# Normed weight jobs: the number of plain fp32 chunks and the step of the layernorm-affine semaphore

A Trainium2 kernel in raw Bass, reviewed for correctness before it was run.

## The reference

~~~python
import math
import jax, jax.numpy as jnp
from jax import lax
import numpy as np
D_MODEL = 2048
BATCH = 1
SEQ = 256
DEPTH = 2
N_A_LAYERS = DEPTH // 2
N_B_LAYERS = DEPTH - N_A_LAYERS
RWKV_HEAD = 64
RWKV_HEADS = D_MODEL // RWKV_HEAD
D_DECAY_LORA = max(32, int(round(1.8 * D_MODEL ** 0.5 / 32)) * 32)
D_AAA_LORA = max(32, int(round(1.8 * D_MODEL ** 0.5 / 32)) * 32)
D_GATE_LORA = max(32, int(round(0.6 * D_MODEL ** 0.8 / 32)) * 32)
GN_EPS = 64e-5
MOBA_HEAD_DIM = 128
MOBA_HEADS = D_MODEL // MOBA_HEAD_DIM
MOBA_BLOCK = 256
MOBA_TOPK = 3
MOBA_Q_CHUNK = 32
NEG = -1e30
D_FF = ((8 * D_MODEL // 3 + 255) // 256) * 256
ALPHA = (2 * DEPTH) ** 0.25
BETA = (8 * DEPTH) ** -0.25
LN_EPS = 1e-5
kernel_name = "yoco_rwkv7_moba_deepnorm"
def _layernorm(x, w, b):
    xf = x.astype(jnp.float32)
    mu = jnp.mean(xf, axis=-1, keepdims=True)
    var = jnp.mean(jnp.square(xf - mu), axis=-1, keepdims=True)
    y = (xf - mu) * lax.rsqrt(var + LN_EPS)
    return (y * w + b).astype(x.dtype)
def _swiglu(x, w_gate, w_up, w_down):
    return (jax.nn.silu(x @ w_gate) * (x @ w_up)) @ w_down
def _rwkv7_step(state, inp):
    r_t, w_t, k_t, v_t, a_t, b_t = inp
    sa = jnp.einsum('bhij,bhj->bhi', state, a_t)
    state = (state * w_t[:, :, None, :]
             + sa[..., None] * b_t[:, :, None, :]
             + v_t[..., None] * k_t[:, :, None, :])
    y = jnp.einsum('bhij,bhj->bhi', state, r_t)
    return state, y
def _rwkv7_scan(r, w, k, v, a, b):
    B, S, H, N = r.shape
    seq = tuple(jnp.moveaxis(t.astype(jnp.float32), 1, 0) for t in (r, w, k, v, a, b))
    state0 = jnp.zeros((B, H, N, N), jnp.float32)
    _, y = lax.scan(_rwkv7_step, state0, seq)
    return jnp.moveaxis(y, 0, 1)
def _rwkv7_time_mix(x, mix, w_r, w_k, w_v, w_o, w0, w1, w2, a0, a1, a2,
                    g1, g2, k_k, k_a, r_k, lnx_w, lnx_b):
    B, S, C = x.shape
    H, N = RWKV_HEADS, RWKV_HEAD
    x_prev = jnp.pad(x, ((0, 0), (1, 0), (0, 0)))[:, :-1]
    xx = x_prev - x
    xr = x + xx * mix[0]
    xw = x + xx * mix[1]
    xk = x + xx * mix[2]
    xv = x + xx * mix[3]
    xa = x + xx * mix[4]
    xg = x + xx * mix[5]
    r = xr @ w_r
    k = xk @ w_k
    v = xv @ w_v
    w_log = -jax.nn.softplus(-(w0 + jnp.tanh(xw @ w1) @ w2)) - 0.5
    decay = jnp.exp(-jnp.exp(w_log.astype(jnp.float32)))
    a = jax.nn.sigmoid(a0 + (xa @ a1) @ a2)
    g = jax.nn.sigmoid(xg @ g1) @ g2
    kk = (k * k_k).astype(jnp.float32).reshape(B, S, H, N)
    kk = kk / jnp.maximum(jnp.sqrt(jnp.sum(kk * kk, axis=-1, keepdims=True)), 1e-12)
    k = k * (1.0 + (a - 1.0) * k_a)
    rh = r.reshape(B, S, H, N).astype(jnp.float32)
    kh = k.reshape(B, S, H, N).astype(jnp.float32)
    vh = v.reshape(B, S, H, N).astype(jnp.float32)
    ah = a.reshape(B, S, H, N).astype(jnp.float32)
    y = _rwkv7_scan(rh, decay.reshape(B, S, H, N), kh, vh, -kk, kk * ah)
    mu = jnp.mean(y, axis=-1, keepdims=True)
    var = jnp.mean(jnp.square(y - mu), axis=-1, keepdims=True)
    yn = ((y - mu) * lax.rsqrt(var + GN_EPS)).reshape(B, S, C) * lnx_w + lnx_b
    bonus = (jnp.sum(rh * kh * r_k, axis=-1, keepdims=True) * vh).reshape(B, S, C)
    return ((yn + bonus).astype(x.dtype) * g) @ w_o
def _shared_kv(h, kv_w_k, kv_w_v):
    B, S, C = h.shape
    H, Dh, BLK = MOBA_HEADS, MOBA_HEAD_DIM, MOBA_BLOCK
    n_blocks = -(-S // BLK)
    pad = n_blocks * BLK - S
    k = (h @ kv_w_k).reshape(B, S, H, Dh).transpose(0, 2, 1, 3)
    v = (h @ kv_w_v).reshape(B, S, H, Dh).transpose(0, 2, 1, 3)
    k_pad = jnp.pad(k, ((0, 0), (0, 0), (0, pad), (0, 0)))
    v_pad = jnp.pad(v, ((0, 0), (0, 0), (0, pad), (0, 0)))
    k_mean = jnp.mean(k_pad.reshape(B, H, n_blocks, BLK, Dh).astype(jnp.float32),
                      axis=3).astype(h.dtype)
    return k_pad, v_pad, k_mean
def _moba_attention(x, w_q, w_o, k_pad, v_pad, k_mean):
    B, S, C = x.shape
    H, Dh, BLK, QC = MOBA_HEADS, MOBA_HEAD_DIM, MOBA_BLOCK, MOBA_Q_CHUNK
    n_blocks = k_pad.shape[2] // BLK
    top_k = max(1, min(MOBA_TOPK, n_blocks - 1))
    scale = Dh ** -0.5
    q = (x @ w_q).reshape(B, S, H, Dh).transpose(0, 2, 1, 3)
    k_blocks = k_pad.reshape(B, H, n_blocks, BLK, Dh)
    v_blocks = v_pad.reshape(B, H, n_blocks, BLK, Dh)
    b_ix = jnp.arange(B)[:, None, None, None]
    h_ix = jnp.arange(H)[None, :, None, None]
    def chunk(c):
        t0 = c * QC
        blk = t0 // BLK
        q_c = lax.dynamic_slice_in_dim(q, t0, QC, axis=2)
        gate = jnp.einsum('bhqd,bhnd->bhqn', q_c, k_mean).astype(jnp.float32)
        gate = jnp.where(jnp.arange(n_blocks) < blk, gate, NEG)
        _, sel = lax.top_k(gate, top_k)
        sel_valid = sel < blk
        k_sel = k_blocks[b_ix, h_ix, sel]
        v_sel = v_blocks[b_ix, h_ix, sel]
        s_sel = jnp.einsum('bhqd,bhqnkd->bhqnk', q_c, k_sel).astype(jnp.float32) * scale
        s_sel = jnp.where(sel_valid[..., None], s_sel, NEG).reshape(B, H, QC, top_k * BLK)
        k_own = lax.dynamic_slice_in_dim(k_pad, blk * BLK, BLK, axis=2)
        v_own = lax.dynamic_slice_in_dim(v_pad, blk * BLK, BLK, axis=2)
        s_own = jnp.einsum('bhqd,bhkd->bhqk', q_c, k_own).astype(jnp.float32) * scale
        q_pos = t0 + jnp.arange(QC)
        k_pos = blk * BLK + jnp.arange(BLK)
        s_own = jnp.where(k_pos[None, :] <= q_pos[:, None], s_own, NEG)
        p = jax.nn.softmax(jnp.concatenate([s_sel, s_own], axis=-1), axis=-1).astype(x.dtype)
        p_sel = p[..., :top_k * BLK].reshape(B, H, QC, top_k, BLK)
        p_own = p[..., top_k * BLK:]
        return (jnp.einsum('bhqnk,bhqnkd->bhqd', p_sel, v_sel)
                + jnp.einsum('bhqk,bhkd->bhqd', p_own, v_own))
    out = lax.map(chunk, jnp.arange(S // QC))
    out = out.transpose(1, 0, 3, 2, 4).reshape(B, S, H * Dh)
    return out @ w_o
def setup_inputs(seed: int = 0) -> dict:
    key = jax.random.key(seed)
    ks = iter(jax.random.split(key, 40))
    f32 = jnp.float32
    D, F, H, N = D_MODEL, D_FF, RWKV_HEADS, RWKV_HEAD
    A, Bn = N_A_LAYERS, N_B_LAYERS
    HD = MOBA_HEADS * MOBA_HEAD_DIM
    def dense(shape, fan_in, scale=1.0):
        return jax.random.normal(next(ks), shape, f32) * (scale * fan_in ** -0.5)
    def noise(shape, s):
        return jax.random.normal(next(ks), shape, f32) * s
    ratio = jnp.arange(D, dtype=f32) / (D - 1)
    w0_base = -6.0 + 5.0 * ratio ** 0.85 + 0.5
    return {
        "x": jax.random.normal(next(ks), (BATCH, SEQ, D), f32),
        "a_mix": jax.random.uniform(next(ks), (A, 6, D), f32, 0.1, 0.9),
        "a_w_r": dense((A, D, D), D),
        "a_w_k": dense((A, D, D), D),
        "a_w_v": dense((A, D, D), D),
        "a_w_o": dense((A, D, D), D, BETA),
        "a_w0": w0_base[None, :] + noise((A, D), 0.1),
        "a_w1": dense((A, D, D_DECAY_LORA), D, 0.1),
        "a_w2": dense((A, D_DECAY_LORA, D), D_DECAY_LORA, 0.1),
        "a_a0": noise((A, D), 0.1),
        "a_a1": dense((A, D, D_AAA_LORA), D, 0.1),
        "a_a2": dense((A, D_AAA_LORA, D), D_AAA_LORA, 0.1),
        "a_g1": dense((A, D, D_GATE_LORA), D),
        "a_g2": dense((A, D_GATE_LORA, D), D_GATE_LORA),
        "a_k_k": 0.85 + noise((A, D), 0.02),
        "a_k_a": 1.0 + noise((A, D), 0.02),
        "a_r_k": -0.04 + noise((A, H, N), 0.02),
        "a_lnx_w": 1.0 + noise((A, D), 0.02),
        "a_lnx_b": noise((A, D), 0.02),
        "kv_w_k": dense((D, HD), D),
        "kv_w_v": dense((D, HD), D),
        "b_w_q": dense((Bn, D, HD), D),
        "b_w_o": dense((Bn, HD, D), HD, BETA),
        "ffn_w_gate": dense((DEPTH, D, F), D),
        "ffn_w_up": dense((DEPTH, D, F), D),
        "ffn_w_down": dense((DEPTH, F, D), F, BETA),
        "ln1_w": 1.0 + noise((DEPTH, D), 0.02),
        "ln1_b": noise((DEPTH, D), 0.02),
        "ln2_w": 1.0 + noise((DEPTH, D), 0.02),
        "ln2_b": noise((DEPTH, D), 0.02),
    }
def reference(x, a_mix, a_w_r, a_w_k, a_w_v, a_w_o, a_w0, a_w1, a_w2, a_a0, a_a1, a_a2,
              a_g1, a_g2, a_k_k, a_k_a, a_r_k, a_lnx_w, a_lnx_b, kv_w_k, kv_w_v,
              b_w_q, b_w_o, ffn_w_gate, ffn_w_up, ffn_w_down, ln1_w, ln1_b, ln2_w, ln2_b):
    h = x
    k_pad = v_pad = k_mean = None
    for layer in range(DEPTH):
        if layer < N_A_LAYERS:
            i = layer
            mixed = _rwkv7_time_mix(h, a_mix[i], a_w_r[i], a_w_k[i], a_w_v[i], a_w_o[i],
                                    a_w0[i], a_w1[i], a_w2[i], a_a0[i], a_a1[i], a_a2[i],
                                    a_g1[i], a_g2[i], a_k_k[i], a_k_a[i], a_r_k[i],
                                    a_lnx_w[i], a_lnx_b[i])
        else:
            j = layer - N_A_LAYERS
            mixed = _moba_attention(h, b_w_q[j], b_w_o[j], k_pad, v_pad, k_mean)
        h = _layernorm(ALPHA * h + mixed, ln1_w[layer], ln1_b[layer])
        h = _layernorm(ALPHA * h + _swiglu(h, ffn_w_gate[layer], ffn_w_up[layer], ffn_w_down[layer]),
                       ln2_w[layer], ln2_b[layer])
        if layer == N_A_LAYERS - 1:
            k_pad, v_pad, k_mean = _shared_kv(h, kv_w_k, kv_w_v)
    return h
_drawn_inputs = setup_inputs
def setup_inputs(seed=0):
    import zlib
    import numpy as np
    out = dict(_drawn_inputs(seed))
    spreads = {}
    factors = {'a_w1': 8.0,
     'a_w2': 8.0,
     'a_a0': 5.771,
     'a_a1': 8.0,
     'a_a2': 8.0,
     'a_k_k': 8.0,
     'a_k_a': 8.0,
     'a_r_k': 7.811,
     'a_lnx_w': 8.0,
     'a_lnx_b': 8.0}
    for name, (base, spread) in spreads.items():
        noise = np.random.default_rng([zlib.crc32(name.encode()), seed]).standard_normal(out[name].shape)
        drawn = base * np.exp(spread * noise) if base else spread * noise
        out[name] = __import__('jax').numpy.asarray(drawn.astype(out[name].dtype))
    for name, factor in factors.items():
        out[name] = (out[name] * factor).astype(out[name].dtype)
    return out
~~~

## The kernel before

This version passed the check below.

Parts that the change does not touch are left out, as marked.

~~~python
from contextlib import ExitStack
import numpy as np
import concourse.bass as bass
from concourse import mybir
F32 = mybir.dt.float32
F32R = mybir.dt.float32r
ALU = mybir.AluOpType
ACT = mybir.ActivationFunctionType
AX = mybir.AxisListType
P = 128
D = 2048
T = 256
TT = T // P
KT = D // P
NB = 512
NJ = D // NB
FF = 5632
FT = FF // P
FB = FF // NB
KC = 2
RING = 4
PLAIN = 3
SOLID = 2
FK = 4
FU = FK * 2
CJ = KT // KC
CF = FT // KC
LR = 96
LG = 256
HD = 64
CHUNK = 64
PAIRS = D // P
GROUPS = PAIRS // 2
EARLY = GROUPS // 2
LATE = GROUPS - EARLY
TURNS = [("value", 4), ("value", 5), ("gate", 0), ("gate", 1), ("value", 6), ("value", 7)] + [("gate", g) for g in range(2, GROUPS)]
UNITS = {"value": KT * TT, "gate": 2 * TT}
SOME = {"sums": 2, "state1": 1, "inner3": 1, "outer3": 1, "outer4": 2, "inner5": 3, "outer5": 4}
FILL = (
    {"inner1": 3, "outer1": 2, "inner2": 2, "state1": 3, "inner3": 2, "outer3": 3, "outer4": 2, "inner5": 3, "outer5": 4},
    SOME,
    {"sums": 2, "state1": 1, "inner3": 1, "outer3": 1, "outer4": 1, "inner5": 4, "outer5": 4},
    SOME,
    SOME,
    {"sums": 2, "state1": 1, "inner3": 1, "outer3": 3, "outer4": 2, "inner5": 3, "outer5": 4},
    {"sums": 4, "state1": 4, "inner3": 2, "outer3": 3, "outer4": 4, "inner5": 3, "outer5": 4},
    {"inner1": 4, "sums": 2, "state1": 2, "inner3": 4, "outer3": 2, "inner4": 2, "outer4": 2, "inner5": 2},
)
WHOLE = 4
ZOUT = [(0, ch) for ch in range(WHOLE, 7)] + [(1, ch) for ch in range(7)] + [(0, 7), (1, 7)]
ZMADE = {4: 1, 5: 2, 6: 3, 0: 4, 1: 5, 2: 6, 3: 7, 7: 8}
STEPS = 8
KEPT = 4
OUT = [(0, ch) for ch in range(5)] + [(1, 0), (0, 5)] + [(1, ch) for ch in range(1, 6)] + [(0, 6), (0, 7), (1, 6), (1, 7)]
LEVELS = 6
RING2 = KT // 2
LORA_BANKS = (4, 2, 6)
XPIECES = (0, 2, 4, 6, 8, 12, 16)
NX = len(XPIECES) - 1
PIECES = (0, 2, 4, 8, 12, 16)
NP = len(PIECES) - 1
HEADS = 16
DEPTH = 2
ALPHA = float((2 * DEPTH) ** 0.25)
LN_EPS = 1e-5
GN_EPS = 64e-5
NEG = -1e30
SCALE = float(P) ** -0.5
DECAY = float(np.exp(-0.5))
C_ID, C_TI, C_IND, C_I64, C_LM, C_AR, C_CAP = np.cumsum(
    [0, P, P, 2, CHUNK, LEVELS * CHUNK, 2 * CHUNK]).tolist()
C_END = C_CAP + 3 * P
def constants():
    i = np.arange(P)
    s, t = i[:, None], i[None, :]
    same = s // CHUNK == t // CHUNK
    c = np.zeros((P, C_END), np.float32)
    c[:, C_ID:C_ID + P] = s == t
    c[:, C_TI:C_TI + P] = np.where(same & (s <= t), -DECAY, 0)
    c[:, C_IND:C_IND + 2] = np.where(s // CHUNK == np.arange(2)[None, :], -DECAY, 0)
    s, t = i[:, None] % CHUNK, np.arange(CHUNK)[None, :]
    c[:, C_I64:C_I64 + CHUNK] = s == t
    for l in range(LEVELS):
        m = 2 ** l
        a, b = (s, t) if l else (t, s)
        c[:, C_LM + l * CHUNK:C_LM + (l + 1) * CHUNK] = (s == t) | ((a // (2 * m) == b // (2 * m)) & (a // m % 2 == 1) & (b // m % 2 == 0))
# ... lines 87 to 94 left out
PH = {}
_c = _j = 0
for _name, _jobs, _per in (("proj", 10, CJ), ("wo", NJ, CJ), ("up0", 2 * FB, CJ), ("down0", NJ, CF), ("kvq", 12, CJ),
                           ("ao", NJ, CJ), ("up1", 2 * FB, CJ), ("down1", NJ, CF)):
    assert _c % RING == 0 and _j % 2 == 0
    PH[_name] = (_c, _j)
    _c += _jobs * _per - (WHOLE if _name == "wo" else 0)
    _j += _jobs
CHUNKS = _c
LANDED = {PH[n][0] + RING + e: e for n in ("up0", "kvq", "up1") for e in range(PLAIN)}
class Count:
    def __init__(self, sem):
        self.sem, self.base, self.n = sem, 0, 0
    def up(self, ins):
        ins.then_inc(self.sem, 1)
        self.n += 1
    def now(self, back=0):
# ... lines 112 to 119 left out
def trunk(nc, x, rows, rwkv_rows, lora, w, consts, ln_rows, y):
    with ExitStack() as ctx:
        def sem(name):
            return ctx.enter_context(nc.semaphore(name))
        def sb(name, shape, dt=F32, stack=ctx):
            return stack.enter_context(nc.sbuf_tensor(name, shape, dt))
# ... lines 126 to 156 left out
        ps = ctx.enter_context(nc.psum_tensor("ps", [P, 8, NB], F32))
# ... lines 158 to 164 left out
        KB = 256
        K_ = carve(big, 0, TT, D)
        L_ = carve(big, 16 * KB, TT, D)
# ... lines 168 to 171 left out
        R_ = carve(big, 40 * KB, TT, D)
        KN_ = carve(big, 56 * KB, TT, D)
        A_ = carve(big, 72 * KB, TT, D)
        xT = carve(big, 88 * KB, KT, T + 1)
        V_ = carve(big, 88 * KB, TT, D)
        xxT = carve(big, 104 * KB + KB // 2, KT, T)
        LK = big[:, 16 * KB:96 * KB].rearrange("p (n x) -> p n x", n=2)
# ... lines 179 to 201 left out
        G = [tmp(place, 8 * 4 * CHUNK).rearrange("p (l x t n h c) -> p l x t n h c", l=2, x=2, t=TT, n=2, h=2) for place in ("rec2", "a2t")]
        RI = [tmp(place, 2, 4, 3, CHUNK) for place in ("rec2", "a2t")]
        XT = [tmp(place, 2, 4 * CHUNK) for place in ("rec2", "a2t")]
        X, Z, XS = tmp("rec2", 2, 4 * CHUNK), tmp("rec2", 2, 4 * CHUNK), tmp("rec2", 4 * CHUNK)
        BK = tmp("rec2", 2, 2, TT, P)
        UHW = tmp("a2t", 2, 4, 2, CHUNK)
        MQ = tmp("a2t", 2, 3, P)
        S = tmp("a2t", 2, 3, CHUNK)
        PC = carve(pad_ring, 0, 3, 2, 4)
# ... lines 211 to 213 left out
        E = carve(big, 36 * KB, 2, TT, 2 * P)
        BH = (A_, K_)
# ... lines 216 to 219 left out
        H = carve(common, 0, TT, D)
# ... lines 221 to 224 left out
        wb_last = carve(a2t, 0, 2, D)
        land = carve(big, 88 * KB, PLAIN, KC, NB)
        spare = alo.rearrange("p (s k m) t -> p s k (m t)", s=RING, k=KC)
        done = carve(held, 0, TT, D)
# ... lines 229 to 235 left out
        QKT = [carve(big, (100 + 4 * n) * KB, 2, 4 * P) for n in range(2)]
        Sm = [carve(big, (108 + 3 * n) * KB, 2, 3 * P) for n in range(2)]
        PT = [carve(big, (114 + 3 * n) * KB, 2, 3 * P) for n in range(2)]
# ... lines 239 to 275 left out
        var_set, root_set, half_set = (sem(n) for n in ("var_set", "root_set", "half_set"))
        xhat_done, ln_tr, ln_aff, ln_hi, h_done = (sem(n) for n in ("xhat_done", "ln_tr", "ln_aff", "ln_hi", "h_done"))
        h_tr, hhi_done, hlo_done = (sem(n) for n in ("h_tr", "hhi_done", "hlo_done"))
        qk_tr, qkt_set, s_made, nm_set, p_set, p_normed, pt_made, pt_set, o_made, o_kept, ohi_set, olo_set, s_read = (
# ... lines 280 to 283 left out
        def _(sp):
# ... lines 285 to 303 left out
            def stream_next(c0, m, cs):
                for ch in range(CJ):
                    rows = m[ch * KC * P:(ch + 1) * KC * P, cs]
                    if ch < PLAIN:
                        sp.wait_ge(chunk_used, c0 - CJ + ch + 1)
                        sp.wait_ge(raw_landed[ch], ((c0 + ch) // RING) * 16)
# ... lines 310 to 386 left out
        def _(pool):
# ... lines 388 to 422 left out
            pstep = Count(pool_step)
            def then(k, ins):
                pstep.up(ins)
                wait_aside(k, pool_step, pstep.now())
            def naturals(g):
# ... lines 428 to 508 left out
        def _(pe):
# ... lines 510 to 609 left out
            for n in range(2 * NJ):
                if n % 2 == 0 and n < 4:
                    pe.wait_ge(lora1_copied, 2 + n)
                if n >= 3:
# ... lines 614 to 682 left out
            def inner(g, l):
                if l == 1 and g:
                    pe.wait_ge(ixt_set, 5 * g)
                pe.wait_ge(ix_set, 5 * g + l)
                quarters(lambda j, h, t, a, u, v: mm(ps[v, a, half(j)], G[g % 2][u, a, 0, t, 0, h], X[u, a, half(j)],
                                                     start=True, stop=True)).then_inc(iz_made, 1)
            def outer(g, l):
                if l == 1:
                    pe.wait_ge(moved, g + 1)
                else:
                    pe.wait_ge(ixt_set, 5 * g + l - 1)
                if l == 4 and g + 1 < GROUPS:
                    pe.wait_ge(pc_set, g + 2)
                pe.wait_ge(iz_set, 5 * g + l)
# ... lines 697 to 705 left out
            def chunks_of(g, a):
                q = lq[a]
                pe.wait_ge(q["uhw_set"], g + 1)
                if a == 0 and g + 2 < GROUPS:
                    pe.wait_ge(cum_read, g + 3)
                bank, own = (A_of(a), B_of(a)), G[g % 2]
# ... lines 712 to 742 left out
            def state(g, c, aside=None):
# ... lines 744 to 749 left out
                for a in (1, 0):
# ... lines 751 to 764 left out
                    last.then_inc(q["s_made"], 1)
                    if a and aside:
                        aside()
            turn = [0, 0]
            def fill(n):
                for _ in range(n):
                    now, i = turn
                    kind, g = TURNS[now]
                    if i == 0 and now:
                        before = [k for k, _ in TURNS[:now]]
                        pe.wait_ge({"value": fill_copied, "gate": gate_kept}[before[-1]], before.count(before[-1]))
# ... lines 776 to 805 left out
            def out_parts(n):
                for _ in range(n):
                    g, k2, t = part[0] // 4, part[0] // 2 % 2, part[0] % 2
                    if part[0] % 4 == 0:
                        pe.wait_ge(fill_landed[g], 16 * (LATE * KT // FK // RING + 1))
                        pe.wait_ge(zt_kept, g + 1)
                    last = mm(ps[:, t, :], zf[:, KC * g + k2, t * P:(t + 1) * P], raw[:, g, k2, :], start=(g == 0 and k2 == 0), stop=False)
                    if part[0] % 4 == 3:
                        last.then_inc(w_used, 1)
                    part[0] += 1
            def slot(s):
# ... lines 817 to 819 left out
                inner(s, 1)
                if old and more:
                    decays(s + 1)
                if not more:
# ... lines 824 to 880 left out
                if n == 0:
                    pe.wait_ge(lora2_copied, 2 * NJ)
                job(c + CJ, j // 2, 1, KT, ahi, alo)
                if n < 2:
                    jobs(c + 2 * CJ, j + 2, NJ - 2, KT, ahi, alo)
            for b in range(2):
                pe.wait_ge(bank_free[b], 6)
            transposes_of(0)
            fill(6)
            for a in range(2):
                products(0, a)
            fill(7)
            values(0)
            fill(7)
            decays(1)
            for s in range(GROUPS):
                slot(s)
            pe.wait_ge(zt_kept, 1)
            z_turned(3, 4)
            pe.wait_ge(zt_kept, 3)
            solutions(GROUPS - 1)
            out_parts(2)
            z_turned(4, 2)
            pe.wait_ge(zt_kept, 4)
            for a in (1, 0):
                chunks_of(GROUPS - 1, a)
            out_parts(2)
            state(GROUPS - 1, 1, lambda: out_parts(1))
            pe.wait_ge(gate_kept, GROUPS)
            z_turned(5, 3)
            out_parts(1)
            state(GROUPS - 1, 2)
            out_parts(2)
            state(GROUPS - 1, 3)
            out_parts(4)
            for q in lq:
                pe.wait_ge(q["y_set"], GROUPS)
            z_turned(6, 6)
            out_parts(4)
            c, j = PH["wo"]
            def z_chunk(e):
                b, ch = ZOUT[e]
                if ch == 0:
                    pe.wait_ge(bank_free[b], j // 2 + 1)
                pe.wait_ge(z_tr_done, ZMADE[ch])
                pe.wait_ge(split_done, c + e + 1)
                for k2 in range(KC):
                    k = ch * KC + k2
                    for t in range(TT):
                        o, tok, s = ps[:, 2 * b + t, :], slice(t * P, (t + 1) * P), e % RING
                        mm(o, ahi[:, k, tok], whi[:, s, k2, :], start=(b == 1 and k == 0), stop=False)
                        mm(o, ahi[:, k, tok], wlo[:, s, k2, :], start=False, stop=False)
                        last = mm(o, alo[:, k, tok], whi[:, s, k2, :], start=False, stop=(k == KT - 1))
                last.then_inc(chunk_used, 1)
            for e in range(len(ZOUT)):
                z_chunk(e)
                if e == 8:
                    z_turned(GROUPS - 1, 5)
            last_two(c + len(ZOUT), j + 2, KT, ahi, alo)
            def normed_job(n, name):
                c, j = PH[name]
                def turned(t, b):
                    pe.wait_ge(xhat_done, (n * TT + t) * NJ + b + 1)
                    if t:
                        pe.wait_ge(ln_aff, n * TT * NJ + b + 1)
                    for k2 in range(4):
                        k = 4 * b + k2
                        last = tr(ps[:, 4 + b, k2 * P:(k2 + 1) * P], Zn[:, t, k * P:(k + 1) * P], ident[:])
                    last.then_inc(ln_tr, 1)
                def plain(t, ch):
                    tok = slice(t * P, (t + 1) * P)
                    pe.wait_ge(ln_aff, (n * TT + t) * NJ + ch // 2 + 1)
                    pe.wait_ge(raw_landed[ch], (c // RING + 1) * 16)
                    for k2 in range(KC):
                        k = ch * KC + k2
                        last = mm(ps[:, t, :], hF[:, k, tok], raw[:, ch, k2, :], start=(k == 0), stop=False)
                    if t:
                        last.then_inc(chunk_used, 1)
                for b in range(NJ):
                    turned(0, b)
                pe.wait_ge(bank_free[0], j // 2 + 1)
                for ch in range(PLAIN):
                    plain(0, ch)
                for b in range(NJ):
                    turned(1, b)
                for ch in range(PLAIN):
                    plain(1, ch)
                for ch in range(PLAIN, CJ):
                    pe.wait_ge(ln_hi, n * CJ + ch - PLAIN + 1)
                    chunk(c, ch, 0, KT, ahi, alo)
                pe.wait_ge(ln_hi, (n + 1) * CJ)
                job(c + CJ, j // 2, 1, KT, ahi, alo)
            def ffn(layer):
                c0, j0 = PH[f"up{layer}"]
                u0 = layer * FB
                def h_transposes(i):
                    pe.wait_ge(bank_free[1], i + (j0 // 2 + 2 - u0))
                    for f in range(4):
                        for t in range(TT):
                            last = tr(ps[:, 4 + f // 2, (f % 2) * T + t * P:(f % 2) * T + (t + 1) * P], gtmp[:, t, f * P:(f + 1) * P], ident[:])
                    last.then_inc(h_tr, 1)
                normed_job(2 * layer, f"up{layer}")
                with pe.Fori(0, FB - 1) as i:
                    job(i * (2 * CJ) + (c0 + 2 * CJ), i + (j0 // 2 + 1), 0, KT, ahi, alo)
                    h_transposes(i + u0)
                    job(i * (2 * CJ) + (c0 + 3 * CJ), i + (j0 // 2 + 1), 1, KT, ahi, alo)
                    pe.wait_ge(hlo_done, i + (u0 + 1))
                c, j = PH[f"down{layer}"]
                pe.wait_ge(hlo_done, u0 + FB - 1)
                pe.wait_ge(bank_free[0], j // 2 + 1)
                for ch in range(CF):
                    if ch == CF - KC:
                        pe.wait_ge(hlo_done, u0 + FB)
                    chunk(c, ch, 0, FT, hThi, hTlo)
                    if ch == 1:
                        h_transposes(u0 + FB - 1)
                job(c + CF, j // 2, 1, FT, hThi, hTlo)
                last_two(c + 2 * CF, j + 2, FT, hThi, hTlo)
            ffn(0)
            normed_job(1, "kvq")
            jobs(PH["kvq"][0] + 2 * CJ, PH["kvq"][1] + 2, 6, KT, ahi, alo)
            c, j = PH["kvq"][0] + 2 * NJ * CJ, PH["kvq"][1] + 2 * NJ
            job(c, j // 2, 0, KT, ahi, alo)
            def heads_tr(i):
                pe.wait_ge(bank_free[i // 2 % 2], (j + i // 2) // 2 + 2)
                if i >= 2:
                    pe.wait_ge(pt_set, i - 1)
                for h in range(2):
                    hs = slice((2 * i + h) * P, (2 * i + h + 1) * P)
                    for n in range(4):
                        last = tr(ps[:, 4 + h, n * P:(n + 1) * P], (Qn, Kn)[n // 2][:, n % 2, hs], ident[:])
                last.then_inc(qk_tr, 1)
            def scores(i):
                pe.wait_ge(qkt_set, i + 1)
                if i >= 2:
                    pe.wait_ge(o_kept if i - 2 < KEPT else olo_set, i - 1)
# ... lines 1017 to 1091 left out
        def _(act):
            A = nc.scalar.activation
            def split_hi(c, u, n):
                for ch in range(n):
                    s = (c + ch if isinstance(c, int) else ch) % RING
                    act.wait_ge(raw_landed[s], ((c + ch) // RING + 1 if isinstance(c, int) else u + ch // RING + 1) * 16)
                    src = raw[:, s]
                    if isinstance(c, int) and c + ch in LANDED:
                        src = land[:, LANDED[c + ch]]
                        act.wait_ge(chunk_used, c + ch - LANDED[c + ch] - RING)
# ... lines 1102 to 1250 left out
            for s in range(GROUPS):
# ... lines 1252 to 1256 left out
                else:
                    outer(s, 1, (lambda: solutions(s - 1, 0)) if s else None)
                if s and more:
                    own_decays(s + 1)
                outer(s, 2)
# ... lines 1262 to 1273 left out
                outer(s, 4)
                if s == 7:
                    for g, bank in ((0, 4), (1, 6), (2, 5)):
                        keep_zt(g, bank)
                if s == 2:
                    keep(5)
                if more:
                    turned(s + 1, 1)
                if s == 6:
                    keep(7)
                if s == 2:
                    keep_gate(0)
                outer(s, 5)
                if more:
                    first(s + 1)
                if s in (2, 6):
                    keep_gate({2: 1, 6: 2}[s])
                if more:
                    for a in (1, 0):
                        value_part(s + 1, a)
                if s:
                    squares(s - 1)
                if s + 2 < GROUPS:
                    decays(s + 2)
            keep_zt(3, 4)
            for a in (1, 0):
                solutions(GROUPS - 1, a)
            keep_gate(GROUPS - 1)
            outputs(GROUPS - 1)
            c = PH["wo"][0]
            def z_hi(g, src):
                k = slice(g * KC, (g + 1) * KC)
                if g >= WHOLE:
                    act.wait_ge(z_tr, g + 1)
                nc.scalar.copy(ahi[:, k], src).then_inc(zhi_done, 1)
            def z_bank(bank):
                return ps[:, bank, :].rearrange("p (k t) -> p k t", k=KC)
            z_hi(4, z_bank(2))
            z_hi(5, z_bank(3))
            split_hi(c, 0, 1)
            split_hi(c + 1, 0, 1)
            squares(GROUPS - 1)
            z_hi(6, z_bank(6))
            split_hi(c + 2, 0, 1)
            for g in range(WHOLE):
                z_hi(g, zf[:, KC * g:KC * (g + 1)])
            split_hi(c + 3, 0, 10)
            z_hi(7, z_bank(5))
            split_hi(c + 13, 0, len(ZOUT) + (NJ - 2) * CJ - 13)
            def quiet_jobs(c0, n, kt):
                per = kt // KC
                with act.Fori(0, n // 2 - 1) as i:
                    split_hi(i * (2 * per) + (c0 + RING), i * (2 * per // RING) + (c0 + RING) // RING, 2 * per)
                c = c0 + (n - 2) * per + RING
                split_hi(c, c // RING, 2 * per - RING)
            def norm_affine(n, c0):
                def affine(t):
                    for b in range(NJ):
                        act.wait_ge(ln_tr, (n * TT + t) * NJ + b + 1)
                        for k2 in range(4):
                            k = 4 * b + k2
                            ins = A(hF[:, k, t * P:(t + 1) * P], ps[:, 4 + b, k2 * P:(k2 + 1) * P], ACT.Identity,
                                    scale=lnT[:, (n * 2) * KT + k:(n * 2) * KT + k + 1],
                                    bias=lnT[:, (n * 2 + 1) * KT + k:(n * 2 + 1) * KT + k + 1])
                            if t == 0 and k < PLAIN:
                                ins.then_inc(hi_done, 1)
                        ins.then_inc(ln_aff, 1)
                affine(0)
                act.wait_ge(raw_landed[PLAIN], (c0 // RING + 1) * 16)
                act.wait_ge(chunk_used, c0 + PLAIN - RING + 1)
                nc.scalar.copy(whi[:, PLAIN], raw[:, PLAIN]).then_inc(hi_done, 1)
                affine(1)
            def held_out():
                act.wait_ge(bank_free[0], (PH["down1"][1] + NJ - 2) // 2 + 2)
                for ch in range(CHUNKS - 2 * RING, CHUNKS):
                    s, late = ch % RING, ch >= CHUNKS - RING
                    act.wait_ge(raw_landed[s], (ch // RING + 1) * 16)
                    if late:
                        act.wait_ge(chunk_used, ch - 2 * RING + 1)
                    nc.scalar.copy(whi[:, s] if late else held_hi[ch - CHUNKS + 2 * RING], raw[:, s]).then_inc(hi_done, 1)
            def ffn(layer):
                c0, _ = PH[f"up{layer}"]
                u0 = layer * FB
                def hidden_hi(i, f0):
                    act.wait_ge(h_tr, i + 1)
                    A(hThi[:, f0, :], ps[:, 4:6, :].rearrange("p a (k t) -> p (a k) t", k=2), ACT.Copy).then_inc(hhi_done, 1)
                split_hi(c0 + RING, c0 // RING + 1, CJ)
                act.wait_ge(chunk_used, c0 + CJ)
                A(gtmp, ps[:, 0:2, :], ACT.Silu).then_inc(bank_free[0], 1)
                split_hi(c0 + RING + CJ, c0 // RING + 1 + CJ // RING, CJ)
                act.wait_ge(h_done, (1 if layer == 0 else 3) * TT)
                with act.Fori(0, FB - 1) as i:
                    c = i * (2 * CJ) + (c0 + 2 * CJ)
                    u = i * (2 * CJ // RING) + (c0 + 2 * CJ) // RING
                    split_hi(c + RING, u + 1, CJ)
                    act.wait_ge(h_tr, i + (u0 + 1))
                    act.wait_ge(chunk_used, c + CJ)
                    A(gtmp, ps[:, 0:2, :], ACT.Silu).then_inc(bank_free[0], 1)
                    hidden_hi(i + u0, bass.ds(i * 4, 4))
                    split_hi(c + (RING + CJ), u + (1 + CJ // RING), CJ)
                c = PH[f"down{layer}"][0] + RING
                split_hi(c, c // RING, 1)
                hidden_hi(u0 + FB - 1, slice((FB - 1) * 4, FB * 4))
                split_hi(c + 1, c // RING, NJ * CF - RING - 1 - layer * 2 * RING)
            norm_affine(0, PH["up0"][0])
            ffn(0)
            norm_affine(1, PH["kvq"][0])
            c = PH["kvq"][0]
            split_hi(c + RING, c // RING + 1, CJ + 6)
            act.wait_ge(h_done, 2 * TT)
            for b in range(2):
                if b == 1:
                    split_hi(c + RING + CJ + 6, 0, 2)
                act.wait_ge(chunk_used, c + (b + 1) * CJ)
                nc.scalar.copy(Kn[:, :, b * NB:(b + 1) * NB], ps[:, 2 * b:2 * b + 2, :]).then_inc(bank_free[b], 1)
            project(c + 2 * CJ, 2, Kn, 2 * NB)
            project(c + NJ * CJ, NJ, Vn)
            q0 = c + 2 * NJ * CJ
            def keep_q(b):
                act.wait_ge(chunk_used, q0 + (b + 1) * CJ)
                nc.scalar.copy(Qn[:, :, b * NB:(b + 1) * NB], ps[:, 2 * (b % 2):2 * (b % 2) + 2, :]).then_inc(bank_free[b % 2], 1)
            def probs(i):
                sm, mx = Sm[i % 2], asm[i % 2]
                act.wait_ge(nm_set, i + 1)
                for h in range(2):
                    A(sm[:, h, 0:P], sm[:, h, 0:P], ACT.Exp, bias=mx[:, 0, 0, h:h + 1], scale=SCALE, accum_out=mx[:, 1, 0, h:h + 1])
                    last = A(sm[:, h, P:3 * P], sm[:, h, P:3 * P], ACT.Exp, bias=mx[:, 0, 1, h:h + 1], scale=SCALE, accum_out=mx[:, 1, 1, h:h + 1])
                last.then_inc(p_set, 1)
            def keep_pt(i):
                act.wait_ge(pt_made, i + 1)
                nc.scalar.copy(PT[i % 2], ps[:, 4:6, 0:3 * P]).then_inc(pt_set, 1)
# ... lines 1405 to 1448 left out
        def _(dve):
            V = nc.vector
            step = Count(dve_step)
            def then(ins):
                step.up(ins)
                dve.wait_ge(dve_step, step.now())
            def rsqrt_seed(dst, src, t):
# ... lines 1456 to 1466 left out
            def split_lo(c, n, s0=0):
                for ch in range(n):
                    s = (s0 + ch) % RING
                    dve.wait_ge(hi_done, c + (ch + 1))
                    src = land[:, LANDED[c + ch]] if isinstance(c, int) and c + ch in LANDED else raw[:, s]
                    V.tensor_tensor(wlo[:, s], src, whi[:, s].bitcast(F32), ALU.subtract).then_inc(split_done, 1)
            V.memset(warm, 0.0).then_inc(warm_set, 1)
# ... lines 1474 to 1492 left out
            def mix(n, m, g):
                if n:
                    dve.wait_ge(chunk_used, n * NJ * CJ - CJ + g + 1)
                if n < 2 and (g >= 2 or n):
                    dve.wait_ge(act_ready, n * (KT // KC) + g - 1)
                for k2 in range(KC):
                    k = g * KC + k2
                    ins = mixed(xxT[:, k] if n == 2 else mtmp[:, g % 2, k2], m, k)
                ins.then_inc(mix_done, 1)
            def tail(n, g):
                dve.wait_ge(mixhi_done, n * (KT // KC) + g + 1)
# ... lines 1504 to 1594 left out
            def first_block(g, a):
                q = lq[a]
                dve.wait_ge(q["g_set"], g + 1)
                ins = V.tensor_tensor(XT[g % 2][:, a].rearrange("p (h t c) -> p h t c", h=2, t=TT),
                                      G[g % 2][:, a, 0, :, 0].rearrange("p t h c -> p h t c"),
                                      mask_lv[:, 0].unsqueeze(1).unsqueeze(1).broadcast_to([P, 2, TT, CHUNK]), ALU.mult)
                if a:
                    ins.then_inc(first_set, 1)
                    dve.wait_ge(first_set, g + 1)
                    V.transpose(X.rearrange("p l c -> p (l c)"), XT[g % 2].rearrange("p l c -> p (l c)")).then_inc(ix_set, 1)
# ... lines 1605 to 1732 left out
            dve.wait_ge(y_normed, GROUPS)
            split_lo(c + 7, 1, 7 % RING)
            finish(GROUPS - 1)
            split_lo(c + 8, 5)
            z_lo(7, z_bank(5))
            def residual(c0, kt, n):
                per = kt // KC
                done = [c0 + (b + 1) * per for b in range(NJ)]
                if n in (0, 2):
                    order = (ZOUT, OUT)[n // 2]
                    done = [c0 + 1 + max(e for e, (b, _) in enumerate(order) if b == 0)] + [c0 + len(order) + m * per for m in range(3)]
                at = c0 + RING + {0: 9, 1: 1, 2: 2 * CJ - RING, 3: 1}[n]
                ends = [n + RING for n in done[:3]] + done[3:]
                if n in (0, 2):
                    ends[0] -= 1
                for b in range(NJ):
                    for ch in range(at, ends[b]):
                        s = ch % RING
                        e = ch - CHUNKS + 2 * RING
                        wh, wl = (held_hi[e], held_lo[e]) if 0 <= e < RING else (whi[:, s], wlo[:, s])
                        dve.wait_ge(hi_done, ch + 1)
                        V.tensor_tensor(wl, raw[:, s], wh.bitcast(F32), ALU.subtract).then_inc(split_done, 1)
                    at = ends[b]
                    if b == NJ - 1:
                        break
                    dve.wait_ge(chunk_used, done[b])
                    if b == 0 and n == 0:
                        dve.wait_ge(h0_in, 16)
                    cs = slice(b * NB, (b + 1) * NB)
                    V.scalar_tensor_tensor(out=Zn[:, :, cs], in0=H[:, :, cs], scalar=ALPHA, in1=ps[:, 2 * (b % 2):2 * (b % 2) + 2, :],
                                           op0=ALU.mult, op1=ALU.add).then_inc(bank_free[b % 2], 1)
                    dve.wait_ge(bank_free[b % 2], (c_jobs[n] + b) // 2 + 2)
                    for t in range(TT):
                        V.bn_stats(stats[:, t, b, :], Zn[:, t, cs])
            def last_block(c0, kt, n, t):
                c_next = c0 + NJ * kt // KC - (WHOLE if n == 0 else 0)
                cs = slice((NJ - 1) * NB, NJ * NB)
                if t == 0:
                    dve.wait_ge(tile_done, n + 1)
                else:
                    dve.wait_ge(chunk_used, c_next)
                ins = V.scalar_tensor_tensor(out=Zn[:, t, cs], in0=H[:, t, cs], scalar=ALPHA, in1=ps[:, 2 + t, :], op0=ALU.mult, op1=ALU.add)
                if t == 0 and c_next == CHUNKS:
                    then(ins)
                elif t == 0:
                    ins.then_inc(split_done, 1)
                    dve.wait_ge(split_done, c_next + 1)
                else:
                    ins.then_inc(bank_free[1], 1)
                    dve.wait_ge(bank_free[1], (c_jobs[n] + NJ - 1) // 2 + 2)
                ins = V.bn_stats(stats[:, t, NJ - 1, :], Zn[:, t, cs])
                if c_next < CHUNKS:
                    ins.then_inc(split_done, 1)
                    dve.wait_ge(split_done, c_next + 2 + t)
                else:
                    then(ins)
                then(V.bn_aggr(mv[:, t, :], stats[:, t]))
                V.tensor_scalar(var[:, t:t + 1], mv[:, t, 1:2], LN_EPS, None, ALU.add).then_inc(var_set, 1)
            def centred(n, t, b):
                if b == 0:
                    dve.wait_ge(root_set, n * TT + t + 1)
                cs = slice(b * NB, (b + 1) * NB)
                V.tensor_scalar(Zn[:, t, cs], Zn[:, t, cs], mv[:, t, 0:1], rstd[:, t:t + 1], ALU.subtract, ALU.mult).then_inc(xhat_done, 1)
            def split_act(n, g):
                dve.wait_ge(ln_aff, (n * TT + 1) * NJ + g // 2 + 1)
                k = slice(g * KC, (g + 1) * KC)
                then(V.tensor_copy(ahi[:, k], hF[:, k]))
                V.tensor_tensor(alo[:, k], hF[:, k], ahi[:, k].bitcast(F32), ALU.subtract).then_inc(ln_hi, 1)
            def norm(n, c_prev, kt, c0):
                for t in range(TT):
                    last_block(c_prev, kt, n, t)
                    for b in range(NJ):
                        centred(n, t, b)
                for g in range(PLAIN, CJ):
                    split_act(n, g)
                    split_lo(c0 + g, 1, g % RING)
                dve.wait_ge(chunk_used, c0 + PLAIN)
                for g in range(PLAIN):
                    split_act(n, g)
            c_jobs = [PH["wo"][1], PH["down0"][1], PH["ao"][1], PH["down1"][1]]
            def natural(n, t, j):
                if j == 0:
                    dve.wait_ge(wb_in, (n + 1) * 16)
                    then(V.tensor_tensor(H[:, t], Zn[:, t], wb[:, 0], ALU.mult))
                else:
                    V.tensor_tensor(H[:, t], H[:, t], wb[:, 1], ALU.add).then_inc(h_done, 1)
            def natural_and_split(n, c0):
                c = c0 + CJ
                for t in range(TT):
                    for j in range(2):
                        split_lo(c, 2, c % RING)
                        natural(n, t, j)
                        c += 2
                split_lo(c, c0 + RING + 2 * CJ - c, c % RING)
            def ffn(layer):
                c0, j0 = PH[f"up{layer}"]
                u0 = layer * FB
                def multiply(c_end, up_seen):
                    dve.wait_ge(bank_free[0], up_seen)
                    dve.wait_ge(chunk_used, c_end)
                    V.tensor_tensor(gtmp, gtmp, ps[:, 2:4, :], ALU.mult).then_inc(bank_free[1], 1)
                def hidden_lo(i, f0):
                    dve.wait_ge(hhi_done, i + 1)
                    V.tensor_tensor(hTlo[:, f0, :], ps[:, 4:6, :].rearrange("p a (k t) -> p (a k) t", k=2),
                                    hThi[:, f0, :].bitcast(F32), ALU.subtract).then_inc(hlo_done, 1)
                natural_and_split(2 * layer, c0)
                with dve.Fori(0, FB - 1) as i:
                    c = i * (2 * CJ) + (c0 + 2 * CJ)
                    multiply(c, i + (j0 // 2 + 2))
                    split_lo(c + RING, CJ)
                    hidden_lo(i + u0, bass.ds(i * 4, 4))
                    split_lo(c + (RING + CJ), CJ)
                multiply(c0 + FB * 2 * CJ, j0 // 2 + FB + 1)
                split_lo(PH[f"down{layer}"][0] + RING, 1)
                hidden_lo(u0 + FB - 1, slice((FB - 1) * 4, FB * 4))
            residual(PH["wo"][0], KT, 0)
            norm(0, PH["wo"][0], KT, PH["up0"][0])
            ffn(0)
            residual(PH["down0"][0], FT, 1)
            norm(1, PH["down0"][0], FT, PH["kvq"][0])
            natural_and_split(1, PH["kvq"][0])
            quiet(PH["kvq"][0] + 2 * CJ, 6)
            q0 = PH["kvq"][0] + 2 * NJ * CJ
            def ahead(at):
                split_lo(q0 + at + RING, 1, at % RING)
            def keep_qkt(i):
                dve.wait_ge(qk_tr, i + 1)
                if i >= 2:
                    dve.wait_ge(s_made, i - 1)
# ... lines 1862 to 1925 left out
_OUT = ((1, T, D), "float32")
def kernel(**inputs):
# ... lines 1928 to 1931 left out
    def give(name, a):
        a = np.ascontiguousarray(a)
        arrays[name] = a
        return nc.dram_tensor(name, a.shape, mybir.dt.from_np(a.dtype), kind="ExternalInput").ap()
# ... lines 1936 to 1946 left out
    y = nc.dram_tensor("y", _OUT[0], F32, kind="ExternalOutput").ap()
# ... lines 1948 to 1950 left out
~~~

## The change

The first weight chunks after each layernorm are multiplied as plain fp32, straight from `raw` and `hF`, so that PE can start before the hi/lo split of the activations is ready. This version cuts these plain chunks from three to two, so one more chunk goes through the split path. ACT now raises `ln_aff` once per pair of k tiles instead of once per bank, so PE and DVE can start on a chunk as soon as its own two k tiles are normalised. The waits on `ln_aff` and the stand-in increments of `hi_done` are recounted to match.

~~~diff
--- before.py
+++ after.py
@@ -18,9 +18,9 @@
 FT = FF // P
 FB = FF // NB
 KC = 2
 RING = 4
-PLAIN = 3
+PLAIN = 2
 SOLID = 2
 FK = 4
 FU = FK * 2
 CJ = KT // KC
@@ -941,16 +941,16 @@
                 c, j = PH[name]
                 def turned(t, b):
                     pe.wait_ge(xhat_done, (n * TT + t) * NJ + b + 1)
                     if t:
-                        pe.wait_ge(ln_aff, n * TT * NJ + b + 1)
+                        pe.wait_ge(ln_aff, n * TT * CJ + 2 * (b + 1))
                     for k2 in range(4):
                         k = 4 * b + k2
                         last = tr(ps[:, 4 + b, k2 * P:(k2 + 1) * P], Zn[:, t, k * P:(k + 1) * P], ident[:])
                     last.then_inc(ln_tr, 1)
                 def plain(t, ch):
                     tok = slice(t * P, (t + 1) * P)
-                    pe.wait_ge(ln_aff, (n * TT + t) * NJ + ch // 2 + 1)
+                    pe.wait_ge(ln_aff, (n * TT + t) * CJ + ch + 1)
                     pe.wait_ge(raw_landed[ch], (c // RING + 1) * 16)
                     for k2 in range(KC):
                         k = ch * KC + k2
                         last = mm(ps[:, t, :], hF[:, k, tok], raw[:, ch, k2, :], start=(k == 0), stop=False)
@@ -1334,11 +1334,12 @@
                             k = 4 * b + k2
                             ins = A(hF[:, k, t * P:(t + 1) * P], ps[:, 4 + b, k2 * P:(k2 + 1) * P], ACT.Identity,
                                     scale=lnT[:, (n * 2) * KT + k:(n * 2) * KT + k + 1],
                                     bias=lnT[:, (n * 2 + 1) * KT + k:(n * 2 + 1) * KT + k + 1])
-                            if t == 0 and k < PLAIN:
+                            if t == 0 and k % KC == 0 and k < PLAIN * KC:
                                 ins.then_inc(hi_done, 1)
-                        ins.then_inc(ln_aff, 1)
+                            if k % KC == KC - 1:
+                                ins.then_inc(ln_aff, 1)
                 affine(0)
                 act.wait_ge(raw_landed[PLAIN], (c0 // RING + 1) * 16)
                 act.wait_ge(chunk_used, c0 + PLAIN - RING + 1)
                 nc.scalar.copy(whi[:, PLAIN], raw[:, PLAIN]).then_inc(hi_done, 1)
@@ -1793,9 +1794,9 @@
                     dve.wait_ge(root_set, n * TT + t + 1)
                 cs = slice(b * NB, (b + 1) * NB)
                 V.tensor_scalar(Zn[:, t, cs], Zn[:, t, cs], mv[:, t, 0:1], rstd[:, t:t + 1], ALU.subtract, ALU.mult).then_inc(xhat_done, 1)
             def split_act(n, g):
-                dve.wait_ge(ln_aff, (n * TT + 1) * NJ + g // 2 + 1)
+                dve.wait_ge(ln_aff, (n * TT + 1) * CJ + g + 1)
                 k = slice(g * KC, (g + 1) * KC)
                 then(V.tensor_copy(ahi[:, k], hF[:, k]))
                 V.tensor_tensor(alo[:, k], hF[:, k], ahi[:, k].bitcast(F32), ALU.subtract).then_inc(ln_hi, 1)
             def norm(n, c_prev, kt, c0):
~~~

## The check

The check is the build for the chip, then a run in the instruction-level simulator with its race detector on. The run must end, and the outputs must be finite and agree with the reference within bounds. The ways it can end:

A. it passes
B. a data race: two accesses to the same memory (SBUF, PSUM or DRAM) that nothing orders, a PSUM bank conflict among them
C. a semaphore race: a wait that different increments can meet, or an increment or clear that is not ordered with a wait and can change what the wait sees
D. deadlock or hang: instructions wait on each other for ever, whether the build finds the cycle, the simulator stops, or the run times out
E. NaN or inf turns up in an output or on the way
F. wrong values: finite, but they differ from the reference by more than the check allows
G. a read of memory that was never written or still holds another tile's data, or an access out of bounds
H. the build refuses the kernel: no space, an operand or instruction that the hardware rules do not allow, or a check of the builder such as low-precision accumulation
I. the chip stops the program with an error

## The review, before the run

**`ln_aff` (ACT raises, PE and DVE wait): safe.** Each `affine(t)` now raises it 8 times, at odd k. `turned(1, b)` waits for `n * TT * CJ + 2 * (b + 1)`, `plain` for `(n * TT + t) * CJ + ch + 1`, and `split_act` for `(n * TT + 1) * CJ + g + 1`. All three match. No instruction carries two increments, since `hi_done` goes on k = 0 and 2 and `ln_aff` on odd k.

**`ln_hi`: safe.** DVE walks g = 2..7 and then 0..1. PE waits for `n * CJ + ch - PLAIN + 1`.

**`land` and `LANDED`: safe where visible.** Both are sized by `PLAIN`. Chunk c0+6 returns to raw slot 2, and the visible part of `stream_next` is parametric.

**PSUM and `hF`: safe.** Banks and start flags are unchanged. `split_act` for the plain k tiles still waits for `chunk_used >= c0 + PLAIN`.

**`split_done` (DVE raises, PE waits): wrong.** Plain chunks have no `split_lo`, so stand-in increments keep the count equal to the chunk number. They sit in `last_block`:
- The `scalar_tensor_tensor` of t = 0 gives one.
- The `bn_stats` of t = 0 and of t = 1 give one each (`dve.wait_ge(split_done, c_next + 2 + t)`).

That is three, written out by hand for `PLAIN = 3`, and the diff does not touch them.

For up0, c0 = 80 + 28 = 108:
- `residual` ends with `split_done` at 108, and the last blocks bring it to 111.
- PE's first split chunk is chunk 110. By the pattern in `z_chunk` it waits for c + ch + 1 = 111, which is already met before `split_lo(110)` runs.
- The other guard is `ln_hi >= 1`, raised by `split_act(0, 2)`. DVE issues that before `split_lo(c0 + g, 1, g % RING)`.

So DVE writes `wlo[:, 2]` while PE may already be reading it, and nothing orders the two. They also overlap in time: the subtract covers 1024 fp32 elements per partition right after the increment that releases PE. Chunk 111 has the same fault on `wlo[:, 3]`, because its wait for 112 is met by chunk 110's split.

`whi[:, 2]` is safe: ACT copies it before `affine(1)`, and `ln_aff` then `ln_hi` carry that order to PE.

**`hi_done` (ACT raises, DVE waits): also wrong, in the other direction.**
- k = 0 and 2 give two increments, reaching 110. The single copy `whi[:, PLAIN]` gives 111.
- Then `ffn` begins at `split_hi(c0 + RING, ...)`, which is chunk 112. With `PLAIN = 3` the single copy covered chunk 3. Now chunks 2 and 3 both need one, and chunk 111 is never copied.
- DVE's wait for 112 before `split_lo(111)` is met by the copy of chunk 112 into `whi[:, 0]`. The subtract then uses a stale `whi[:, 3]`, and reads `raw[:, 3]` with no visible wait on `raw_landed[3]` for that chunk. This may be a second race, slightly later.

**Liveness.** Nothing stalls before the first race: ACT's raw and `ln_tr` waits, the plain matmuls, `split_act(0, 2)` and `hi_done >= 111` are all met. If the run continued, ACT would end down0 with `hi_done` at 371 while `residual` waits for 372. ACT's next step is `norm_affine(1)`, which depends on DVE's `xhat_done`, so the engines would hang there. That is far later than the race.

**Semaphore races.** The visible increments of `split_done` all come from DVE and those of `hi_done` from ACT, so each is ordered. A doubtful reuse of `raw_landed[3]` by chunk 115 comes only after PE has used chunk 111.

**Numerics.** Stale hi with a compensating lo would lose precision, but the race precedes any comparison.

**Least trusted place:** the three `split_done` increments in `last_block`, together with the single `whi[:, PLAIN]` copy in `norm_affine`. Both encode `PLAIN = 3` and `RING - PLAIN = 1`.

A 2%, B 83%, C 4%, D 7%, E 0.5%, F 2%, G 1%, H 0.3%, I 0.2%

Forecast: B.

## The result

The version failed with a data race.

~~~text
RaceCondition: Single-core race (core 0)
WRITE(raw) without proper synchronization with prior op WRITE(raw) that updates raw_landed2 to 448, but this WRITE only waited on raw_landed2 >= 432. Both are SDMA packets (numbered per (queue, engine) ring, over the whole run, in the order their producers registered them): prior is packets on HWDGE queue of SP (qSPDynamicHW) engines 0,1,2,3,4,5,6,7,8,9,10,11,12,13,14,15 (#144 on engine 0); current is packets on HWDGE queue of SP (qSPDynamicHW) engines 0,1,2,3,4,5,6,7,8,9,10,11,12,13,14,15 (#148 on engine 0): same ring (engine 0), but no packet from #144 up to (not including) #148 carries DMB  [cut]
Prior Instruction I-431 :  SP DMACopy wait:S[split_done]>=107 out=[dt.float32@raw_set+2048:[[4096, 128], [512, 2], [1, 512]]] in=[dt.float32@w_gate_set+2883584:[[5632, 128], [720896, 2], [1, 512]]] queue=qSPDynamicHW mode=Copy oob_is_err=True cce_op=AluOpType.bypass single_packet=False ant_dge_precooked=True  update:S[raw_landed2]+=16
Current Instruction I-441 :  SP DMACopy wait:S[split_done]>=111 out=[dt.float32@raw_set+2048:[[4096, 128], [512, 2], [1, 512]]] in=[dt.float32@w_gate_set+8650752:[[5632, 128], [720896, 2], [1, 512]]] queue=qSPDynamicHW mode=Copy oob_is_err=True cce_op=AluOpType.bypass single_packet=False ant_dge_precooked=True  update:S[raw_landed2]+=16
~~~

## The repair

A later version passed the same check. Against the failing version:

~~~diff
--- before.py
+++ after.py
@@ -1776,21 +1776,21 @@
                 if t == 0 and c_next == CHUNKS:
                     then(ins)
                 elif t == 0:
                     ins.then_inc(split_done, 1)
                     dve.wait_ge(split_done, c_next + 1)
                 else:
                     ins.then_inc(bank_free[1], 1)
                     dve.wait_ge(bank_free[1], (c_jobs[n] + NJ - 1) // 2 + 2)
                 ins = V.bn_stats(stats[:, t, NJ - 1, :], Zn[:, t, cs])
-                if c_next < CHUNKS:
+                if c_next < CHUNKS and t:
                     ins.then_inc(split_done, 1)
-                    dve.wait_ge(split_done, c_next + 2 + t)
+                    dve.wait_ge(split_done, c_next + PLAIN)
                 else:
                     then(ins)
                 then(V.bn_aggr(mv[:, t, :], stats[:, t]))
                 V.tensor_scalar(var[:, t:t + 1], mv[:, t, 1:2], LN_EPS, None, ALU.add).then_inc(var_set, 1)
             def centred(n, t, b):
                 if b == 0:
                     dve.wait_ge(root_set, n * TT + t + 1)
                 cs = slice(b * NB, (b + 1) * NB)
                 V.tensor_scalar(Zn[:, t, cs], Zn[:, t, cs], mv[:, t, 0:1], rstd[:, t:t + 1], ALU.subtract, ALU.mult).then_inc(xhat_done, 1)
@@ -1798,19 +1798,26 @@
                 dve.wait_ge(ln_aff, (n * TT + 1) * CJ + g + 1)
                 k = slice(g * KC, (g + 1) * KC)
                 then(V.tensor_copy(ahi[:, k], hF[:, k]))
                 V.tensor_tensor(alo[:, k], hF[:, k], ahi[:, k].bitcast(F32), ALU.subtract).then_inc(ln_hi, 1)
             def norm(n, c_prev, kt, c0):
                 for t in range(TT):
                     last_block(c_prev, kt, n, t)
                     for b in range(NJ):
                         centred(n, t, b)
-                for g in range(PLAIN, CJ):
+                split_lo(c0 + PLAIN, 1, PLAIN)
+                dve.wait_ge(raw_landed[RING - 1], (c0 // RING + 1) * 16)
+                dve.wait_ge(chunk_used, c0)
+                V.tensor_copy(whi[:, RING - 1], raw[:, RING - 1]).then_inc(hi_done, 1)
+                split_act(n, PLAIN)
+                split_lo(c0 + RING - 1, 1, RING - 1)
+                split_act(n, RING - 1)
+                for g in range(RING, CJ):
                     split_act(n, g)
                     split_lo(c0 + g, 1, g % RING)
                 dve.wait_ge(chunk_used, c0 + PLAIN)
                 for g in range(PLAIN):
                     split_act(n, g)
             c_jobs = [PH["wo"][1], PH["down0"][1], PH["ao"][1], PH["down1"][1]]
             def natural(n, t, j):
                 if j == 0:
                     dve.wait_ge(wb_in, (n + 1) * 16)
~~~

## Which parts matter

Each of these was run through the same check:

- only the part of the repair at lines 1785 to 1787 (from `if c_next < CHUNKS:`) of the failing version: deadlocked ("DeadlockException: Deadlock detected! / simulate(): machine quiescent with 65 timeline(s) still parked — deadlock: /   core 0 I-13475: parked on SemWait { wait: SyncWait { sync_type: semaphore, id: 225, ant_name: Some("ln_tr"), wait_mode: sem_ge_imm, wait_value: Some(9), wait_reg: None }, receive_overhead_ns: 8 }")
- only the part of the repair at lines 1807 to 1807 (from `for g in range(PLAIN, CJ):`) of the failing version: failed with a data race, as before

## Why

**The fault.** `PLAIN` went from 3 to 2, but `last_block` still raises `split_done` three times as a stand-in for plain chunks. The `scalar_tensor_tensor` of t = 0 raises it once, and the `bn_stats` of t = 0 and t = 1 once each. The `wait_ge(split_done, c_next + 2 + t)` beside the latter two also encodes three.

**The numbers.** up0 starts at chunk 108. Three stand-ins take `split_done` from 108 to 111, which now claims that chunk 110 has been split. With `PLAIN = 2`, chunk 110 is the first chunk that really needs `split_lo`.

**The message.**
- Both writes go to offset 2048 of `raw`, which is slot 2 (1024 elements per slot).
- The prior source offset is 2883584 / 5632 = row 512, so ch = 2, chunk 110. Its landing raises `raw_landed2` to 28 * 16 = 448.
- The current source offset is 8650752 / 5632 = row 1536, so ch = 6, chunk 114. It waits for `split_done>=111`.

A real `split_lo` of chunk 110 waits for `hi_done` 111. That comes from ACT's copy after `raw_landed[PLAIN]` reached 448, so `split_done` 111 would prove that chunk 110 had landed and been read. The third stand-in proves neither. SP therefore knows only 432, the landing of chunk 106, and refills the slot.

With `PLAIN = 3` this did not arise. `LANDED` sent chunk 114 to `land`, and chunk 110 needed no split.

**The repair of the race.** The hunk at `if c_next < CHUNKS and t:` drops the t = 0 `bn_stats` increment and makes the wait `c_next + PLAIN`. `split_done` then stops at 110, and 111 can come only from the split of chunk 110. That is a true ordering, not a silenced check. Run alone, this hunk ends the race and the program deadlocks instead. The other hunk alone leaves the race.

**The second fault.** ACT raises `hi_done` to 110 by stand-ins and to 111 by copying `whi[:, PLAIN]`, then goes on with chunk 112. Chunk 111 is never copied, so the count stays one short.

In code order:
- ACT finishes `ffn(0)`, whose last copy is chunk 371 (`hi_done` 371), and enters `norm_affine(1)`. There it waits for `ln_tr` 9, which is n = 1, t = 0, b = 0.
- DVE, in `residual` for down0, must split chunk 371 and needs `hi_done` 372. `norm(1)` with its `xhat_done` comes after that.
- PE raises that `ln_tr` in `normed_job(1)`, after `xhat_done` 9 and after down0.

So ACT waits for PE, PE for DVE and DVE for ACT. The tool prints the `ln_tr` wait; the DVE and PE ends come from counting.

The hunk at line 1807 supplies the missing copy: `V.tensor_copy(whi[:, RING - 1], raw[:, RING - 1]).then_inc(hi_done, 1)`, behind waits on `raw_landed[RING - 1]` and `chunk_used`. It has nothing to do with the reported race, but both hunks together gave the passing version.

The repair does not touch the new `ln_aff` counts.

**Not settled.** No run tests the two added waits singly, or the moving of `split_lo(c0 + PLAIN, 1, PLAIN)` ahead of `split_act`. The shown lines do not say what orders DVE's new `hi_done` increment against ACT's for chunk 112. Whether PE would also race on `wlo` in the failing version was not run separately, since the detector stopped at `raw`.

## On a chip

Yes: the load of chunk 114 may overwrite `raw[:, 2]` before ACT's copy and DVE's subtract have read chunk 110, giving wrong weights with no error; this rests on the code. The Trainium skill's page "DMA: Bandwidth & Descriptors" adds that DMAs on one queue or engine need not complete their writes in order, so sharing the SP ring is no protection. The short `hi_done` count would by the same arithmetic stop the kernel on a chip too; it was shown only as a simulator deadlock, with the race repaired.

## The review in hindsight

The letter and the cause were right. The deciding step was counting the three increments in `last_block` by hand: "`residual` ends with `split_done` at 108, and the last blocks bring it to 111."

The reported pair was another one. The review headed the semaphore "`split_done` (DVE raises, PE waits)" and predicted a race on `wlo[:, 2]`. The tool shows that SP also waits on `split_done` before it refills `raw`. That wait stands in lines left out. The review did note that "Chunk c0+6 returns to raw slot 2", but closed the item as safe where visible without asking what frees that slot. SP is released by the t = 1 `bn_stats`, well before PE reaches chunk 110.

One claim had no line behind it: reuse by chunk 115 "comes only after PE has used chunk 111". The message shows slot refills gated on `split_done`; by the same pattern chunk 115 would wait for 112, which the split of chunk 110 would meet.

The hang forecast agrees with the run as far as the tool shows: the review counted `hi_done` 371 against 372, with ACT in `norm_affine(1)`, and the run of the first hunk alone stopped at `ln_tr` 9. That run did not report the "second race, slightly later" on `whi[:, 3]` and `raw[:, 3]`.

## What to carry to other kernels

When a constant sets how many items skip a step, find every increment that stands in for a skipped item, including those written out by hand, and recount them. Check too that each item that no longer skips the step gets the real work together with its increment. One stand-in too many released a waiter early, which was a race here; the real copy of chunk 111, missing with its increment, left a later wait unmet, which was a deadlock once the race was repaired. List every engine that waits on the semaphore, the DMA issuer that refills the buffer among them, and ask what each value proves about the slot.
